# A change to a kernel

A Trainium2 kernel in Tile. Each change is traced through the code before it is run; then its result is given, and at the end why.

## The inputs

From the reference program:

~~~python
D_MODEL = 1024
BATCH = 1
SEQ = 256
DEPTH = 2
HEAD_DIM = 64
A_HEADS = 8
B_HEADS = 4
C_HEADS = 4
A_WIDTH = A_HEADS * HEAD_DIM
B_WIDTH = B_HEADS * HEAD_DIM
C_WIDTH = C_HEADS * HEAD_DIM
MIX_WIDTH = A_WIDTH + B_WIDTH + C_WIDTH
MOBA_BLOCK = 256
MOBA_TOPK = 3
MOBA_QCHUNK = 128
RET_CHUNK = 256
MLSTM_CHUNK = 128
PAD_MULT = 256
CONV_K = 4
RMS_EPS = 1e-6
HEAD_NORM_EPS = 1e-5
ROPE_BASE = 10000.0
SPLIT_SIZES = [A_WIDTH] * 4 + [B_WIDTH] * 4 + [C_WIDTH] * 5 + [C_HEADS, C_HEADS]
N_IN = sum(SPLIT_SIZES)
DEPTH_2 = 1
GRID_W = 64
D_MIX = D_MODEL
N_Q_HEADS = 8
N_KV_HEADS = 2
GQA_GROUP = N_Q_HEADS // N_KV_HEADS
ATTN_W = N_Q_HEADS * HEAD_DIM
KV_W = N_KV_HEADS * HEAD_DIM
LRU_W = D_MIX - ATTN_W
LRU_BLOCKS = 8
LRU_BW = LRU_W // LRU_BLOCKS
LRU_C = 8.0
CONV_W = 4
CONV_PAD_L = 2
ROPE_THETA = 10000.0
ROPE_HALF = HEAD_DIM // 2
Q_BLOCK = 128
N_EXPERTS = 32
TOP_K = 4
D_FF = D_MODEL
SWIGLU_ALPHA = 1.702
SWIGLU_LIMIT = 7.0
MOE_BLOCK = 256
NORM_EPS = 1e-5
def setup_inputs(seed=0):
    out = dict(first_inputs(seed))
    for name, value in second_inputs(seed + 1).items():
        if name != "x":
            out[name + "_2"] = value
    return out
def setup_inputs(seed=0):
    import zlib
    import numpy as np
    out = dict(_drawn_inputs(seed))
    spreads = {}
    factors = {'b_gate_2': 8.0, 'b_up_2': 24.172, 'b_down_2': 8.0}
    for name, (base, spread) in spreads.items():
        noise = np.random.default_rng([zlib.crc32(name.encode()), seed]).standard_normal(out[name].shape)
        drawn = base * np.exp(spread * noise) if base else spread * noise
        out[name] = __import__('jax').numpy.asarray(drawn.astype(out[name].dtype))
    for name, factor in factors.items():
        out[name] = (out[name] * factor).astype(out[name].dtype)
    return out
~~~

## The kernel

This version passes the check below. Parts that the changes do not touch are left out, as marked.

~~~python
from collections import deque
from contextlib import ExitStack
import numpy as np
import concourse.bass as bass
import concourse.tile as tile
from concourse import mybir
F32 = mybir.dt.float32
F32R = mybir.dt.float32r
I32 = mybir.dt.int32
AF = mybir.ActivationFunctionType
OP = mybir.AluOpType
AX = mybir.AxisListType
NEG = -1e30
CAP = 64
LOOK = 3
def _cols(v):
    return np.asarray(v).reshape(-1, 128).T
def _col_layout():
    at, off = {}, 0
# ... lines 20 to 22 left out
    ):
        at[name] = (off, n)
        off += n
    return at, off
COLS, NCOLS = _col_layout()
ROWS = {"final": (0, 1024), "final2": (1024, 1024), "gb0": (2048, 8), "gb1": (2056, 8), "qg": (2064, 64),
        "kg": (2128, 64), "br": (2192, 32)}
NROWS = 2224
CST = {}
def _constants():
# ... lines 33 to 35 left out
    def add(name, a):
        a = np.asarray(a, f).reshape(128, -1)
        CST[name] = (sum(b.shape[1] for b in parts), a.shape[1])
        parts.append(a)
    add("ident", np.eye(128))
    slopes = np.exp2(f(-8.0) * np.arange(1, 9, dtype=f) / f(8)).astype(f)
    def bias(q, k):
# ... lines 43 to 45 left out
    add("abias", np.concatenate([bias(p, p), bias(p + 128, np.arange(256))], axis=2))
    lg = np.log(f(1) - np.exp2(f(-5) - np.arange(4, dtype=f))).astype(f)
    def decay(k, q):
        d = q[None, :] - k[:, None]
        e = np.exp(lg[None, :, None] * np.maximum(d, 0)[:, None, :].astype(f)) * f(0.125)
        return np.where(d[:, None, :] >= 0, e, f(0))
    add("decay", np.concatenate([decay(p, np.arange(256)), decay(p + 128, p + 128)], axis=2))
    add("mask", np.concatenate([np.where(p[:, None] > p[None, :], f(1e30), f(0)), np.zeros((128, 128), f)], axis=1))
    pos = (np.arange(2)[None, :] * 128 + p[:, None]).astype(f)
    th = (f(1) / (f(10000.0) ** np.linspace(0, 1, 32, dtype=f))).astype(f)
    ang = pos[:, :, None] * th
# ... lines 57 to 60 left out
    add("ccos", np.concatenate([np.cos(a) for a in rc for _ in range(2)], axis=2))
    add("csin", np.concatenate([s * np.sin(a) for a in rc for s in (-1, 1)], axis=2))
    add("before", (p[:, None] < p[None, :]))
    add("slot", np.tile(np.arange(64), 2)[None, :] + np.zeros((128, 1)))
    add("owner", np.where(p[:, None] // 64 == p[None, :] // 64, p[:, None] % 32, -1))
# ... lines 66 to 69 left out
SEC2 = [("q", 0, 512), ("kv", 512, 256), ("lx", 768, 512), ("lg", 1280, 512)]
SPLIT2 = "AV VV AV VG AV AG AG AG VG AG VG VV AG AG VG VG VG VG VV AV AG AG VV VV".split()
def _prep(i):
    a = {k: np.asarray(v) for k, v in i.items()}
    z = {}
    def tiles(w, c, n):
        return np.ascontiguousarray(w[:, c:c + n].reshape(2, 4, 128, n).transpose(0, 2, 1, 3).reshape(2, 128, 4 * n))
    for l in range(2):
        for name, c, n in SEC1:
            z[f"w{l}_{name}"] = tiles(a["w_in"][l], c, n)
# ... lines 80 to 84 left out
        z[f"w2_{name}"] = tiles(w2[:, heads] if name == "q" else w2, c, n)
    for h in range(2):
        z[f"w2_o{h}"] = tiles(a["w_out_2"][0], 512 * h, 512)
    for name in ("w_gate_2", "w_up_2", "w_down_2"):
        w = a[name][0].reshape(32, 4, 2, 128, 1024).transpose(0, 1, 3, 2, 4)
        z[name] = np.ascontiguousarray(w).reshape(32, 4, 128, 2048)
    z["w_router"] = a["w_router_2"][0].reshape(8, 128, 32).transpose(1, 0, 2).reshape(128, 256)
    bd = np.zeros((128, 2, 2, 4, 128), np.float32)
    for g, name in enumerate(("lru_wa_2", "lru_wi_2")):
        w = a[name][0]
        for h in range(2):
            bd[64 * h:64 * h + 64, :, g, :, 64 * h:64 * h + 64] = w[:, h::2].transpose(2, 0, 1, 3)
# ... lines 97 to 104 stand in the diff
        c[:, COLS[name][0] + off:COLS[name][0] + off + v.shape[1]] = v
    for l in range(2):
        put(f"norm{l}", a["norm_w"][l])
        put(f"y{l}", a["ret_norm_w"][l])
        put(f"y{l}", a["mlstm_norm_w"][l], 2)
        put(f"cw{l}", a["conv_w"][l])
        put(f"cb{l}", a["conv_b"][l])
    put("n1g", a["norm1_g_2"][0])
    put("final", a["final_norm_w"])
    put("cw2", a["conv_w_2"][0])
    put("cb2", a["conv_b_2"][0])
    put("ba", a["lru_ba_2"][0])
# ... lines 117 to 125 left out
    z["x"] = np.ascontiguousarray(a["x"].reshape(2, 128, 1024).transpose(1, 0, 2))
# ... lines 127 to 132 left out
        if after is not None and after in self.chains:
# ... lines 134 to 155 left out
def _build(tc, T, out):
    nc = tc.nc
    V, S, G, PE = nc.vector, nc.scalar, nc.gpsimd, nc.tensor
    ctx = ExitStack()
    keep = ctx.enter_context(tc.tile_pool(name="keep", bufs=1))
    small = ctx.enter_context(tc.tile_pool(name="small", bufs=2))
    big = ctx.enter_context(tc.tile_pool(name="big", bufs=1))
    def slot(i, dt=F32):
        return big.tile([128, 2048], dt, name=f"s{i}")
    order, seq = [], []
    def sections(prefix, secs, pairs):
        for n, _, c in secs:
            for h in range(2):
                seq.extend([(len(order), 0), (len(order), 1)])
                order.append((f"{prefix}_{n}", h, c))
        at = {}
        for p in pairs:
            h = p // 4
            for c in range(2):
                if (c, h) not in at:
                    at[c, h] = len(order)
                    order.append((f"{prefix}_o{c}", h, 512))
                seq.append((at[c, h], p % 4 // 2))
# ... lines 179 to 186 left out
    def give(*slots):
        free.extend(slots)
        while free and nxt[0] < len(order):
            name, ix, n = order[nxt[0]]
            i = free.popleft()
            t = slot(i)
            m = 2 if nxt[0] == 0 else 4
            for o in range(0, 4, m):
                nc.sync.dma_start(t[:, o * n:(o + m) * n], T[name][ix][:, o * n:(o + m) * n])
            loaded[nxt[0]] = (t, i)
            nxt[0] += 1
    def release(i):
        give(loaded.pop(i)[1])
# ... lines 200 to 202 left out
    nc.scalar.dma_start(cst[:, :128], T["const"][:, CST["ident"][0]:CST["ident"][0] + 128])
    for hf in range(2):
        nc.sync.dma_start(x[:, hf, :], T["x"][:, hf, :])
    nc.scalar.dma_start(cols, T["cols"])
    ident, before, slots, owner = (cst[:, o:o + 128] for o in range(0, 512, 128))
    give(0, 1, 2, 3)
    one = keep.tile([128, 256], F32, name="one")
    V.memset(one, 1.0)
    rbc = keep.tile([128, 256], F32, name="rbc")
    def col(name, j, n=1):
        return cols[:, COLS[name][0] + j:COLS[name][0] + j + n]
    def load_const(d, name):
        o, n = CST[name]
        nc.sync.dma_start(d, T["const"][:, o:o + n])
    def load_row(d, name, q=None):
        o, n = ROWS[name]
        (q or nc.scalar).dma_start(d, T["rows"][0:1, o:o + n].to_broadcast([128, n]))
    def sm(name, *shape, dt=F32, bufs=None):
        return small.tile([128, *shape], dt, name=name, bufs=bufs or 2)
    def rsqrt(y, v, n, room=None):
        i, t = room or (sm("rs_i", 20, dt=I32)[:, :n], sm("rs_t", 20)[:, :n])
        V.tensor_scalar(i, v.bitcast(I32), 1, None, op0=OP.arith_shift_right)
        V.tensor_scalar(y.bitcast(I32), i, -1.0, float(0x5F3759DF), op0=OP.mult, op1=OP.add)
        for _ in range(3):
# ... lines 227 to 229 left out
    def rstd(y, ss, n, width, eps):
        v = sm("ms", 20)[:, :n]
        V.tensor_scalar(v, ss, 1.0 / width, eps, op0=OP.mult, op1=OP.add)
        rsqrt(y, v, n)
    def log1p(y, n):
        s, s2, p = (sm(f"l1_{k}", 8)[:, :n] for k in range(3))
        V.tensor_scalar(s, y, 2.0, None, op0=OP.add)
        V.reciprocal(s, s)
        V.tensor_tensor(s, s, y, op=OP.mult)
        V.tensor_tensor(s2, s, s, op=OP.mult)
# ... lines 240 to 242 left out
        V.scalar_tensor_tensor(p, p, 1.0, s, op0=OP.add, op1=OP.mult)
        V.tensor_scalar(p, p, 2.0, None, op0=OP.mult)
# ... lines 245 to 251 left out
    ps = p1.enter_context(tc.tile_pool(name="ps", bufs=1, space=bass.MemoryType.PSUM))
    mid = p1.enter_context(tc.tile_pool(name="mid", bufs=2))
    def bank(tag, bufs=1):
        return ps.tile([128, 512], F32, name=tag, bufs=bufs)
    npj = [0]
    def pj(s=None):
        npj[0] += 1
        return bank("pj" + (s or "ab"[(npj[0] - 1) // 2 % 2]), 2)
    def sc():
        return bank("sc", 2)
    def two(t):
        return t.rearrange("p (a b) -> p a b", a=2)
# ... lines 264 to 267 left out
    def split_chunk():
# ... lines 269 to 271 left out
        t = slot(4 + pos[0] % (LOOK + 1), F32R).rearrange("p (a k c) -> p a k c", a=2, k=2)
# ... lines 273 to 277 left out
        if eh == "A":
            S.activation(h, w, AF.Copy)
        else:
            V.tensor_copy(h, w)
        (V if el == "V" else G).tensor_tensor(lo, w, h.bitcast(F32), op=OP.subtract)
# ... lines 283 to 291 left out
    def mm3(d, ah, al, bh, bl, start, stop):
        PE.matmul(d, ah, bh, start=start, stop=False, skip_group_check=True)
        PE.matmul(d, ah, bl, start=False, stop=False, skip_group_check=True)
        PE.matmul(d, al, bh, start=False, stop=stop, skip_group_check=True)
    def sec_tok(a, n=512, s=None):
        t = [pj(s), pj(s)]
        for c in range(4):
            h, lo = next_chunk()
            for k in range(2):
                kt = 2 * c + k
                for hf in range(2):
                    q = slice(128 * hf, 128 * hf + 128)
                    mm3(t[hf][:, :n], a[0][:, kt, q], a[1][:, kt, q], h[:, k, :], lo[:, k, :], kt == 0, kt == 7)
                todo.turn()
        return t
    def sec_feat(a, s=None):
        t = [pj(s), pj(s)]
        for c in range(4):
            h, lo = next_chunk()
            for k in range(2):
                kt = 2 * c + k
                for fb in range(4):
                    f = slice(128 * fb, 128 * fb + 128)
                    d = t[fb // 2][:, 256 * (fb % 2):256 * (fb % 2) + 256]
                    mm3(d, h[:, k, f], lo[:, k, f], a[0][:, kt, :], a[1][:, kt, :], kt == 0 and fb % 2 == 0, kt == 7)
                todo.turn()
        return [two(v) for v in t]
    def split_T(t, dst, kt, g):
        S.activation(dst[0][:, kt, :], t, AF.Copy, scale=g)
        V.scalar_tensor_tensor(dst[1][:, kt, :], t, g, dst[0][:, kt, :].bitcast(F32), op0=OP.mult, op1=OP.subtract)
    def to_T(src, dst, kt, gain):
        t = two(bank("tr"))
        for i in range(2):
            for hf in range(2):
                PE.transpose(t[:, i, 128 * hf:128 * hf + 128], src(kt + i, hf), ident)
        for i in range(2):
            split_T(t[:, i, :], dst, kt + i, gain(kt + i) if gain else 1.0)
    def parts(i):
        return [slot(i + k, F32R).rearrange("p (k t) -> p k t", k=8) for k in range(2)]
    last = [None]
    def x_T(hf, t=None):
        if t is None:
            t = [two(bank("tr")), two(bank("pv")), two(sc()), two(sc())]
        for kt in range(8):
            last[0] = PE.transpose(t[kt // 2][:, kt % 2, 128 * hf:128 * hf + 128], x[:, hf, 128 * kt:128 * kt + 128], ident)
        return t
    def x_stats(eps, junk, bc=True, on_act=False):
        ss, r, rh = sm("ss", 2), sm("rr", 2), sm("rh", 2)
        for hf in range(2):
            sum_sq(ss[:, hf:hf + 1], x[:, hf, :], junk[:, hf, :], hf or on_act)
        rstd(r, ss, 2, 1024, eps)
        V.tensor_scalar(rh, r, 0.5, None, op0=OP.mult)
        if bc:
            spread(r)
        return r, rh
    def spread(r):
        def step():
            t = bank("tr")
            for hf in range(2):
                PE.matmul(t[:, 128 * hf:128 * hf + 128], r[:, hf:hf + 1].to_broadcast([128, 128]), ident, start=True, stop=True)
            S.activation(rbc, t[:, 0:256], AF.Copy)
        todo.add((3, step))
    def out_proj(yT, pairs):
        t = [[pj(), pj()] for _ in range(2)]
        for j, p in enumerate(pairs[:-1]):
            if j == 2:
                todo.flush()
            for c in range(2):
                h, lo = next_chunk()
                for k in range(2):
                    for hf in range(2):
                        q = slice(128 * hf, 128 * hf + 128)
# ... lines 364 to 367 left out
        for hf in range(2):
            q = slice(128 * hf, 128 * hf + 128)
# ... lines 370 to 373 left out
        for hf in range(2):
# ... lines 375 to 377 left out
    def silu2(dst, src):
        t = mid.tile([128, 512], F32, name="th")[:, :src.shape[-1]]
        S.activation(t, src, AF.Tanh, scale=0.5)
        V.scalar_tensor_tensor(dst, t, 1.0, src, op0=OP.add, op1=OP.mult)
    def gate2(dst, src, r):
        t = mid.tile([128, 512], F32, name="t2")[:, :src.shape[-1]]
        S.activation(t, src, AF.Copy, scale=r)
        silu2(dst, t)
    def head_norm(y, gate, dst):
        v, g = (u.rearrange("p a (h d) -> p (a h) d", d=64) for u in (y, gate))
        st = {}
        def centre():
            s1 = sm("hn1", 8)
            V.tensor_reduce(s1, v, axis=AX.X, op=OP.add)
            V.tensor_scalar(s1, s1, 1.0 / 64, None, op0=OP.mult)
            V.tensor_tensor(v, v, s1[:, :, None].to_broadcast([128, 8, 64]), op=OP.subtract)
            st["sq"] = mid.tile([128, 512], F32, name="t2")
            S.activation(st["sq"], y.rearrange("p a b -> p (a b)"), AF.Square)
        def scale():
# ... lines 397 to 400 left out
        def gated():
            V.scalar_tensor_tensor(dst, y, 0.5, gate, op0=OP.mult, op1=OP.mult)
        return [(1, centre), (2, scale), (3, gated)]
    s21, s22, s23 = slot(21), slot(22), slot(23)
    decay, mask = s23[:, 0:1536].rearrange("p (h q) -> p h q", h=4), s23[:, 1536:1792]
# ... lines 406 to 420 left out
    def hybrid(l, xt):
        hT, yT = parts(8), parts(10)
        for kt in range(8):
# ... lines 424 to 429 left out
        t13, t14, t15, t16, t17, t18 = (slot(i) for i in range(13, 19))
# ... lines 431 to 442 left out
        st = {}
# ... lines 444 to 561 left out
        def a_mix(hf):
            t = bank("pv")
# ... lines 564 to 566 left out
            q = sm("arec", 8)
            for g in range(2):
                V.reciprocal(q[:, 4 * g:4 * g + 4], st["sum", hf, g])
            g = heads(gA[:, hf, :])
            G.tensor_tensor(g, g, q[:, :, None].to_broadcast([128, 8, 64]), op=OP.mult)
            V.scalar_tensor_tensor(y[:, hf, 0:512], t, 0.5, gA[:, hf, :], op0=OP.mult, op1=OP.mult)
        V.memset(cv[:, :, :, 64:65], 1.0)
        t = sec_tok(hT)
        for hf in range(2):
            S.activation(cv[:, hf, :, 0:64], heads(t[hf][:, 0:256]), AF.Copy, scale=r[:, hf:hf + 1])
            S.activation(co[:, hf, :], t[hf][:, 256:512], AF.Tanh, scale=rh[:, hf:hf + 1])
        G.tensor_scalar(co, co, 0.5, 0.5, op0=OP.mult, op1=OP.add)
        t = sec_feat(hT)
        rb = rbc[:, None, :].to_broadcast([128, 2, 256])
# ... lines 581 to 584 left out
        t = sec_tok(hT, 264)
        gz = sm("gz", 2, 8)
        st["gz"] = gz
        for hf in range(2):
# ... lines 589 to 594 left out
        t = sec_tok(hT)
        todo.finish(c_conv)
        for hf in range(2):
            s, o = heads(t[hf]), heads(rt[:, hf, :])
            cs = rcos[:, None, 64 * hf:64 * hf + 64].to_broadcast([128, 8, 64])
            sn = rsin[:, None, 64 * hf:64 * hf + 64]
            r1 = mid.tile([128, 512], F32, name="t2")
            V.scalar_tensor_tensor(o, s, r[:, hf:hf + 1], cs, op0=OP.mult, op1=OP.mult)
            for a, b in ((0, 32), (32, 0)):
                V.scalar_tensor_tensor(heads(r1)[:, :, a:a + 32], s[:, :, b:b + 32], r[:, hf:hf + 1],
                                       sn[:, :, a:a + 32].to_broadcast([128, 8, 32]), op0=OP.mult, op1=OP.mult)
# ... lines 606 to 609 left out
        todo.add((2, c_last), after=c_sc)
        st["b_T"] = todo.add((3, lambda: b_T(0)), (1, lambda: b_T(1)))
        t = sec_tok(hT)
        for hf in range(2):
            S.activation(bv[:, hf, :], t[hf][:, 0:256], AF.Copy, scale=r[:, hf:hf + 1])
# ... lines 615 to 619 left out
        t = sec_feat(hT)
        for i in range(2):
            V.scalar_tensor_tensor(aq[:, 2 * i:2 * i + 2, :], t[i], 0.125, rb, op0=OP.mult, op1=OP.mult)
        t = sec_feat(hT)
# ... lines 624 to 629 left out
        t = sec_tok(hT)
        for hf in range(2):
            gate2(gA[:, hf, :], t[hf], r[:, hf:hf + 1])
        t = sec_tok(hT)
        todo.flush()
        for hf in range(2):
            S.activation(av[:, hf, :], t[hf], AF.Copy, scale=r[:, hf:hf + 1])
        todo.add((2, lambda: a_mix(0)), (1, lambda: a_mix(1)), (3, lambda: to_T(ysrc, yT, 0, None)), (1, lambda: to_T(ysrc, yT, 2, None)))
        out_proj(yT, PAIRS1)
    def mixer(xt):
        hT, yT = parts(8), parts(10)
        gain = sm("gain", 8, bufs=1)
        V.tensor_tensor(gain, col("n1g", 0, 8), col("final", 0, 8), op=OP.mult)
        for kt in range(8):
            split_T(xt[kt // 2][:, kt % 2, :], hT, kt, gain[:, kt:kt + 1])
        r = two_norms()
        y = two(slot(12))
        four = lambda v: v.rearrange("p (a b) -> p a b", a=4)
        flat = lambda v: v.rearrange("p a b -> p (a b)")
        t13, t14, t15, t16, t17, t18, t21, t22, t23 = (slot(i) for i in (13, 14, 15, 16, 17, 18, 21, 22, 23))
        cx, xc = four(t13[:, 0:1024]), four(t13[:, 1024:2048])
        pT = [t14[:, 1024 * k:1024 * k + 1024].rearrange("p (h q) -> p h q", h=8) for k in range(2)]
        aT, va = t15[:, 0:1280].rearrange("p (a b) -> p a b", a=5), two(t15[:, 1280:1536])
        ct, sn = (t15[:, o:o + 256].rearrange("p (j a d) -> p j a d", j=2, a=2) for o in (1536, 1792))
        gl = two(t16[:, 0:1024])
        hs = [four(t16[:, 1024:2048]), four(t18[:, 0:1024])]
        qk = two(t17[:, 0:1280])
        cc, cs = two(t17[:, 1280:1408]), two(t17[:, 1408:1536])
        la = [four(t18[:, 1024:2048]), four(t22[:, 1024:2048])]
        li = [four(t22[:, 0:1024]), four(t23[:, 0:1024])]
        lt = [four(t23[:, 1024:2048]), four(t17[:, 0:1024])]
        lw = t21.rearrange("p (d g b f) -> p d g b f", d=2, g=2, b=4)
        nc.scalar.dma_start(t21, T["lru_w"])
        load_const(flat(cc), "ccos")
        load_const(flat(cs), "csin")
        lam, hb = sm("lam", 3, 8, bufs=1), sm("hb", 2, 8, bufs=1)
        l, m4 = col("lam", 0, 8), lam[:, 1, :]
        V.scalar_tensor_tensor(lam[:, 0, :], l, -1.0, l, op0=OP.mult, op1=OP.max)
        S.activation(lam[:, 0, :], lam[:, 0, :], AF.Exp, scale=-1.0)
        p = log1p(lam[:, 0, :], 8)
        V.tensor_scalar(m4, l, -1.0, 0.0, op0=OP.mult, op1=OP.max)
        V.tensor_tensor(m4, m4, p, op=OP.add)
        V.tensor_scalar(m4, m4, 4.0, None, op0=OP.mult)
# ... lines 673 to 675 left out
        for j, g in enumerate(("qg", "kg")):
            gr = t17[:, 1536 + 64 * j:1600 + 64 * j]
            load_row(gr, g)
            G.tensor_tensor(ct[:, j], cc, gr[:, None, :].to_broadcast([128, 2, 64]), op=OP.mult)
            for c in range(0, 64, 16):
                o = c + 16 if c % 32 == 0 else c - 16
                G.tensor_tensor(sn[:, j, :, c:c + 16], cs[:, :, c:c + 16], gr[:, None, o:o + 16].to_broadcast([128, 2, 16]),
                                op=OP.mult)
        st = {}
        def conv(b):
            w = lambda j: col("cw2", 4 * j + b)
            V.tensor_scalar(xc[:, b, :], cx[:, b, :], w(2), col("cb2", b), op0=OP.mult, op1=OP.add)
            for j, d, c in ((0, slice(2, 256), slice(0, 254)), (1, slice(1, 256), slice(0, 255)), (3, slice(0, 255), slice(1, 256))):
                V.scalar_tensor_tensor(xc[:, b, d], cx[:, b, c], w(j), xc[:, b, d], op0=OP.mult, op1=OP.add)
        def gate_pre(d, b):
            t = two(pj("b"))
# ... lines 692 to 694 left out
            a, i, tt = la[d][:, b, :], li[d][:, b, :], lt[d][:, b, :]
            S.activation(a, t[:, 0, :], AF.Tanh, scale=0.5, bias=hb[:, 0, j:j + 1])
            S.activation(i, t[:, 1, :], AF.Tanh, scale=0.5, bias=hb[:, 1, j:j + 1])
            S.activation(tt, a, AF.Tanh, scale=lam[:, 1, j:j + 1], bias=lam[:, 1, j:j + 1])
            S.activation(a, a, AF.Exp, scale=lam[:, 2, j:j + 1], bias=lam[:, 2, j:j + 1])
        def scan_in(d):
            a, i, tt, q = flat(la[d]), flat(li[d]), flat(lt[d]), flat(hs[d])
            V.scalar_tensor_tensor(i, i, 1.0, flat(xc), op0=OP.add, op1=OP.mult)
            G.tensor_tensor(q, a, a, op=OP.mult)
            V.scalar_tensor_tensor(tt, q, 1.0, tt, op0=OP.add, op1=OP.mult)
            S.activation(tt, tt, AF.Sqrt, scale=0.25)
            (V if d else G).tensor_tensor(i, i, tt, op=OP.mult)
        def scan(d):
            for b in range(4):
                o = slice(None, None, -1) if d else slice(None)
                V.tensor_tensor_scan(hs[d][:, b, o], la[d][:, b, o], li[d][:, b, o], 0.0, OP.mult, OP.add)
        qn = sm("qn", 2, 10, bufs=1)
        def rope():
            v, (s1, o) = qk.rearrange("p a (h d) -> p a h d", d=64), (two(u[:, 0:1280]) for u in (flat(y), t14))
            ss, sq = sm("qs", 2, 10, bufs=1), t14[:, 1280:1920]
# ... lines 715 to 717 left out
            for hf in range(2):
                for j, h0, n in ((0, 0, 8), (1, 8, 2)):
                    h = slice(h0, h0 + n)
                    V.tensor_tensor(heads(s1[:, hf, :])[:, h, :], v[:, hf, h, :], ct[:, j, hf, :][:, None, :].to_broadcast([128, n, 64]),
# ... lines 722 to 724 left out
                    for b in range(2):
                        V.tensor_tensor(o4[:, :, :, b, :], v4[:, :, :, 1 - b, :], s4[:, None, :, b, :].to_broadcast([128, n, 2, 16]),
# ... lines 727 to 729 left out
            for hf in range(2):
                k = v[:, hf, 8:10, :]
                V.tensor_tensor(k, k, qn[:, hf, 8:10, None].to_broadcast([128, 2, 64]), op=OP.mult)
        def rope_T(blocks):
            t = bank("tr")
            for i, b in enumerate(blocks):
                for hf in range(2):
                    o = 256 * i + 128 * hf
                    PE.transpose(t[:, o:o + 128], qk[:, hf, 128 * b:128 * b + 128], ident)
            n = len(blocks)
            S.activation(aT[:, blocks[0]:blocks[0] + n, :], t[:, :256 * n].rearrange("p (a b) -> p a b", b=256), AF.Copy,
                         scale=0.125 if blocks[0] < 4 else 1.0)
        def scores(hf, g):
            pr = mid.tile([128, 4, 256], F32, name="apr")
            mx, su = sm("amx", 4), sm("asum", 4, bufs=4)
            st["pr", hf, g], st["sum", hf, g] = pr, su
            for b in range(2):
                t, p = sc(), slice(64 * b, 64 * b + 64)
# ... lines 748 to 750 left out
                V.tensor_reduce(mx[:, b::2], two(t), axis=AX.X, op=OP.max, negate=True)
                V.tensor_tensor(mx[:, b::2], mx[:, b::2], qn[:, hf, 4 * g + b:4 * g + 4:2], op=OP.mult)
                for i in range(2):
                    j = 2 * i + b
                    S.activation(pr[:, j, :], t[:, 256 * i:256 * i + 256], AF.Exp, bias=mx[:, j:j + 1],
                                 scale=qn[:, hf, 4 * g + j:4 * g + j + 1], accum_out=su[:, j:j + 1])
        def trans(hf, g, kb):
            t = bank("tr")
            for j in range(4):
                PE.transpose(t[:, 128 * j:128 * j + 128], st["pr", hf, g][:, j, 128 * kb:128 * kb + 128], ident)
# ... lines 761 to 763 left out
            else:
                S.activation(d, t, AF.Copy)
        def mixed(hf):
            t = bank("pv")
            q = sm("arec", 8)
            for g in range(2):
                V.reciprocal(q[:, 4 * g:4 * g + 4], st["sum", hf, g])
# ... lines 771 to 776 left out
            for b in range(2):
                V.tensor_tensor(heads(y[:, hf, 256 * b:256 * b + 256]), heads(t[:, 256 * b:256 * b + 256]),
                                q[:, b::2][:, :, None].to_broadcast([128, 4, 64]), op=OP.mult)
        def out_norm(c):
            ss, q = sm("oss", 2), sm(f"orr{c}", 2, bufs=1)
            jk = t13 if c else flat(mid.tile([128, 4, 256], F32, name="apr"))
# ... lines 783 to 785 left out
            st["norm", c] = q
        ysrc = lambda kt, hf: y[:, hf, 128 * kt:128 * kt + 128]
        og = lambda kt: col("og", kt)
        rb = rbc[:, None, :].to_broadcast([128, 2, 256])
        def s_lx():
            t = sec_feat(hT, "b")
            for i in range(2):
                V.tensor_tensor(cx[:, 2 * i:2 * i + 2, :], t[i], rb, op=OP.mult)
        def s_q():
            t = sec_tok(hT, s="b")
            for hf in range(2):
                S.activation(qk[:, hf, 0:512], t[hf], AF.Copy, scale=r[:, hf:hf + 1])
        def s_kv():
            t = sec_tok(hT, 256, "a")
            for hf in range(2):
                S.activation(qk[:, hf, 512:640], t[hf][:, 0:128], AF.Copy, scale=r[:, hf:hf + 1])
                S.activation(va[:, hf, :], t[hf][:, 128:256], AF.Copy, scale=r[:, hf:hf + 1])
        def s_lg():
            t = sec_tok(hT, s="a")
            for hf in range(2):
                g = gl[:, hf, :]
                u, z = (mid.tile([128, 512], F32, name=n) for n in ("t2", "th"))
                S.activation(z, t[hf], AF.Copy, scale=r[:, hf:hf + 1])
# ... lines 809 to 811 left out
                S.activation(u, u, AF.Tanh, scale=0.7978845608028654)
                V.scalar_tensor_tensor(g, u, 1.0, z, op0=OP.add, op1=OP.mult)
        def lru_out(hf):
            t = bank("pv")
            for b in range(4):
                PE.transpose(t[:, 128 * b:128 * b + 128], hs[0][:, b, 128 * hf:128 * hf + 128], ident)
# ... lines 818 to 826 left out
        for hf, order in ((0, ((0, 0), (0, 1), (1, 0), (1, 1))), (1, ((0, 0), (1, 0), (1, 1), (0, 1)))):
# ... lines 828 to 838 left out
            gate_pre(0, b)
        for b in range(4):
            gate_pre(1, b)
        scan_in(0)
        s_lg()
        scan(0)
        scan_in(1)
        scan(1)
        lru_add()
        lru_out(0)
        lru_out(1)
        out_norm(1)
# ... lines 851 to 857 stand in the diff
                w = [next_chunk(), next_chunk()]
                for hf in range(2):
                    q = slice(128 * hf, 128 * hf + 128)
                    for o in range(2):
                        h, lo = w[o]
                        for k in range(2):
                            mm3(t[o][hf], yT[0][:, p + k, q], yT[1][:, p + k, q], h[:, k, :], lo[:, k, :],
                                p + k == 4 * c, p + k == 4 * c + 3)
            for hf in range(2):
# ... lines 867 to 873 stand in the diff
        ss, v, q = (sm(n, 4, bufs=1) for n in ("ss4", "v4", "r4"))
        for hf in range(2):
            V.tensor_tensor(u[:, hf, :], x[:, hf, :], fg, op=OP.mult)
            S.activation(junk, x[:, hf, :], AF.Square, accum_out=ss[:, hf:hf + 1])
            S.activation(junk, u[:, hf, :], AF.Square, accum_out=ss[:, 2 + hf:3 + hf])
        V.tensor_scalar(v[:, 0:2], ss[:, 0:2], 1.0 / 1024, 1e-6, op0=OP.mult, op1=OP.add)
        V.tensor_scalar(v[:, 2:4], ss[:, 2:4], 1.0 / 1024, None, op0=OP.mult)
        V.scalar_tensor_tensor(v[:, 2:4], v[:, 0:2], 1e-5, v[:, 2:4], op0=OP.mult, op1=OP.add)
        rsqrt(q, v, 4)
        for hf in range(2):
            V.tensor_scalar(x[:, hf, :], u[:, hf, :], q[:, hf:hf + 1], None, op0=OP.mult)
        spread(q[:, 2:4])
        return q[:, 2:4]
    def busy(ins, n, t):
        with tc.issue_after(ins.ins) if ins else ExitStack():
            for _ in range(n):
                PE.matmul(t[:, 0:128], one[:, 0:128], one[:, 0:128], start=True, stop=True)
    for l in range(2):
        if not l:
            busy(None, 6, bank("pjb", 2))
        t = x_T(0)
        x_T(1, t)
        if not l:
            busy(last[0], 8, bank("pjb", 2))
        hybrid(l, t)
    t = x_T(0)
    x_T(1, t)
    mixer(t)
    p1.close()
# ... lines 903 to 931 stand in the diff
            t = two(tt[kt // 2])[:, kt % 2, :]
            if kt % 2:
                V.tensor_scalar(xT[:, kt, :], t, col("n2g", kt), None, op0=OP.mult)
# ... lines 935 to 949 stand in the diff
        for hf in range(2):
            V.scalar_tensor_tensor(lg[:, hf, 0:32], t[:, 32 * hf:32 * hf + 32], r[:, hf:hf + 1], br, op0=OP.mult, op1=OP.add)
            V.max(m8[:, hf, :], lg[:, hf, 0:32])
            V.tensor_copy(sel[:, hf, 0:4], m8[:, hf, 0:4])
            V.match_replace(mr[:, hf, :], sel[:, hf, :], lg[:, hf, :], 100.0 * NEG)
            V.tensor_tensor(mask[:, hf, :], mr[:, hf, 0:32], lg[:, hf, 0:32], op=OP.not_equal)
            V.tensor_scalar(nv[:, hf, 0:1], m8[:, hf, 0:1], -1.0, None, op0=OP.mult)
            S.activation(gates[:, hf, :], lg[:, hf, 0:32], AF.Exp, bias=nv[:, hf, 0:1])
            V.scalar_tensor_tensor(gates[:, hf, :], gates[:, hf, :], 1.0, mask[:, hf, :], op0=OP.mult, op1=OP.mult,
                                   accum_out=nv[:, hf, 1:2])
            V.reciprocal(nv[:, hf, 1:2], nv[:, hf, 1:2])
            V.tensor_scalar(gates[:, hf, :], gates[:, hf, :], nv[:, hf, 1:2], None, op0=OP.mult)
        t = bank("u")
        PE.matmul(t[:, 0:32], before, mask[:, 0, :], start=True, stop=True)
        PE.matmul(t[:, 32:64], one[:, 0:128], mask[:, 0, :], start=True, stop=False)
# ... lines 965 to 1005 stand in the diff
        for k in range(2):
            if k:
# ... lines 1008 to 1017 stand in the diff
            r = sm("rj", 2)
            V.tensor_scalar(r, rank[:, :, e], -64.0 * j, None, op0=OP.add)
# ... lines 1020 to 1170 stand in the diff
    for hf in range(2):
        r, i, q = (a[:, hf:hf + 1] for a in (rr, ri, rt))
        rsqrt(r, v[:, hf:hf + 1], 1, (i.bitcast(I32), q))
        a, b = xh[:, hf, 0:512], xh[:, hf, 512:1024]
        S.activation(a, a, AF.Copy, scale=r)
        V.tensor_scalar(b, b, r, None, op0=OP.mult)
        nc.sync.dma_start(out[0, 128 * hf:128 * hf + 128, :], xh[:, hf, :])
    ctx.close()
_OUTS = [((1, 256, 1024), "float32")]
def kernel(**inputs):
    import concourse.bacc as _bacc
    from concourse.bass_utils import run_bass_kernel_spmd as _run
    nc = _bacc.Bacc("TRN2", target_bir_lowering=False, num_devices=1)
    arrays = {f"in_{k}_dram": v for k, v in _prep(inputs).items()}
    args = {k[3:-5]: nc.dram_tensor(k, v.shape, mybir.dt.from_np(v.dtype), kind="ExternalInput").ap() for k, v in arrays.items()}
# ... lines 1186 to 1190 left out
~~~

## The check

Each version is built for the chip and then run in the instruction-level simulator with its race detector on. The run must end, and the outputs must be finite and agree with the reference within bounds. A version can fail by a data race, a semaphore race, a deadlock, NaN or inf, wrong values, a read of memory that it has not written, or a refusal by the build. The simulator fills memory that was never written with NaN and refuses most reads of bytes that still belong to an earlier tile. Tile gives a tile its slot at its first write; tiles of one tag take their slots in the order in which the code first writes them, while other ready work may be reordered; a deadlock over slots is found when the kernel is built.

## Change 1, to the kernel above

~~~diff
--- before.py
+++ after.py
@@ -97,8 +97,7 @@
     z["lru_w"] = bd.reshape(128, 2048)
     b = np.stack([a["b_gate_2"][0], a["b_up_2"][0]], axis=1).reshape(32, 2, 2, 512).transpose(2, 0, 1, 3)
     z["bias"] = np.stack([b, b], axis=1).reshape(128, 1024)
-    z["b_down"] = a["b_down_2"][0][:, :768].reshape(32, 3, 256).transpose(1, 0, 2).reshape(96, 256)
-    z["b_down_end"] = a["b_down_2"][0][:, 768:].reshape(32, 2, 128).transpose(1, 0, 2).reshape(64, 128)
+    z["b_down"] = a["b_down_2"][0]
     c = np.zeros((128, NCOLS), np.float32)
     def put(name, v, off=0):
         v = _cols(v)
@@ -851,7 +850,7 @@
         to_T(ysrc, yT, 4, og)
         to_T(ysrc, yT, 6, og)
         give(8, 9)
-        give(13, 15, 16, 17, 18, 21)
+        give(13, 14, 15, 16, 17, 18, 21)
         for c in (PAIRS2[0] // 4, PAIRS2[2] // 4):
             t = [[pj(), pj()] for _ in range(2)]
             for p in (4 * c, 4 * c + 2):
@@ -867,7 +866,7 @@
                 for o in range(2):
                     d = x[:, hf, 512 * o:512 * o + 512]
                     V.scalar_tensor_tensor(d, t[o][hf], st["norm", c][:, hf:hf + 1], d, op0=OP.mult, op1=OP.add)
-        give(4, 5, 6, 7)
+        give(4, 5, 6, 7, 10, 11)
     def two_norms():
         u, fg, junk = two(slot(12)), slot(23)[:, 0:1024], slot(23)[:, 1024:2048]
         load_row(fg, "final")
@@ -903,29 +902,29 @@
     ps = ctx.enter_context(tc.tile_pool(name="pm", bufs=1, space=bass.MemoryType.PSUM))
     ew = ctx.enter_context(tc.tile_pool(name="ew", bufs=1))
     bias = ew.tile([128, 1024], F32R, name="bias")
-    more_h = [ew.tile([128, 512], F32, name=f"more{j}") for j in range(3)]
-    nc.scalar.dma_start(rbc[0:96, :], T["b_down"])
     gates, rank = (sm(n, 2, 32, bufs=1) for n in ("gates", "rank"))
     count = small.tile([1, 32], I32, name="count", bufs=1)
-    xp = [slot(i, F32R).rearrange("p (a b) -> p a b", a=2) for i in (12, 23)]
-    t14 = slot(14)
+    t22, t23 = slot(22), slot(23)
+    xh = slot(12).rearrange("p (a b) -> p a b", a=2)
+    def yw(dt):
+        t = ew.tile([128, 1024], dt, name="yw")
+        return t[:, 0:512], t[:, 512:1024]
+    raw = ew.tile([128, 1024], F32, name="yw")
     def split_bias():
-        for k in range(2):
-            b, d = more_h[1 + k], bias[:, 512 * k:512 * k + 512]
-            nc.scalar.dma_start(b, T["bias"][:, 512 * k:512 * k + 512])
-            S.activation(d, b, AF.Copy)
-            for p in (slice(32, 64), slice(96, 128)):
-                V.tensor_tensor(d[p], b[p], d[p].bitcast(F32), op=OP.subtract)
+        S.activation(bias, raw, AF.Copy)
+        for p in (slice(32, 64), slice(96, 128)):
+            V.tensor_tensor(bias[p], raw[p], bias[p].bitcast(F32), op=OP.subtract)
     def router():
-        xT = slot(10).rearrange("p (k t) -> p k t", k=8)
-        wr, br = t14[:, 0:256], t14[:, 1536:1568]
-        lg, mr = (t14[:, o:o + 72].rearrange("p (a b) -> p a b", a=2) for o in (1568, 1640))
-        mask, m8, sel, nv = (t14[:, o:o + n].rearrange("p (a b) -> p a b", a=2)
-                             for o, n in ((1712, 64), (1776, 16), (1792, 16), (1808, 4)))
+        xT = t23.rearrange("p (k t) -> p k t", k=8)
+        wr, br = t22[:, 1024:1280], t22[:, 1280:1312]
+        lg, mr = (t22[:, o:o + 72].rearrange("p (a b) -> p a b", a=2) for o in (1312, 1384))
+        mask, m8, sel, nv = (t22[:, o:o + n].rearrange("p (a b) -> p a b", a=2)
+                             for o, n in ((1456, 64), (1520, 16), (1536, 16), (1552, 4)))
         nc.scalar.dma_start(wr, T["w_router"])
         load_row(br, "br")
-        r, _ = x_stats(1e-5, two(slot(22)), False, True)
-        tt = [bank(n) for n in ("pk", "tr", "st", "y")]
+        nc.scalar.dma_start(raw, T["bias"])
+        r, _ = x_stats(1e-5, xh, False, True)
+        tt = [bank(n) for n in ("a00", "a01", "a10", "a11")]
         x_T(0, [two(t) for t in tt])
         x_T(1, [two(t) for t in tt])
         for kt in range(8):
@@ -935,15 +934,13 @@
             else:
                 S.activation(xT[:, kt, :], t, AF.Copy, scale=col("n2g", kt))
         for hf in range(2):
-            S.activation(xp[0][:, hf, :], x[:, hf, :], AF.Copy, scale=r[:, hf:hf + 1])
-            V.scalar_tensor_tensor(xp[1][:, hf, :], x[:, hf, :], r[:, hf:hf + 1], xp[0][:, hf, :].bitcast(F32),
-                                   op0=OP.mult, op1=OP.subtract)
+            V.tensor_scalar(xh[:, hf, :], x[:, hf, :], r[:, hf:hf + 1], None, op0=OP.mult)
         t = bank("g")
         for hf in range(2):
             for kt in range(8):
                 ins = PE.matmul(t[:, 32 * hf:32 * hf + 32], xT[:, kt, 128 * hf:128 * hf + 128], wr.rearrange("p (k e) -> p k e", k=8)[:, kt, :],
                           start=kt == 0, stop=kt == 7)
-            busy(ins, 8 if hf else 4, bank("cb", 2))
+            busy(ins, 8 if hf else 4, bank("m2"))
         for k in range(4):
             V.memset(lg[:, :, 32 + k:33 + k], NEG * (k + 1))
             V.memset(sel[:, :, 4 + k:5 + k], NEG * (k + 1))
@@ -965,41 +962,22 @@
         PE.matmul(t[:, 32:64], before, mask[:, 1, :], start=False, stop=True)
         for hf in range(2):
             ins = PE.matmul(t[0:1, 64:96], one[:, 0:1], mask[:, hf, :], start=hf == 0, stop=hf == 1)
-        busy(ins, 4, bank("cb", 2))
+        busy(ins, 4, bank("m2"))
         V.scalar_tensor_tensor(rank, mask, -1000.0, t[:, 0:64].rearrange("p (a b) -> p a b", a=2), op0=OP.mult, op1=OP.add)
         V.tensor_scalar(rank, rank, 1000.0, None, op0=OP.add)
         V.tensor_copy(count, t[0:1, 64:96])
-    def last_bias():
-        t = bank("tr")
-        gx = ew.tile([128, 2, 96], F32, name="gx")
-        V.tensor_copy(gx.rearrange("p a (q e) -> p a q e", q=3), gates[:, :, None, :].to_broadcast([128, 2, 3, 32]))
-        for hf in range(2):
-            PE.transpose(t[0:96, 128 * hf:128 * hf + 128], gx[:, hf, :], ident)
-        V.tensor_copy(one[0:96, :], t[0:96, 0:256])
-        for q, w, o in ((0, rbc, 0), (1, rbc, 256), (2, rbc, 512), (0, b_down, 768), (1, b_down, 896)):
-            p, n = slice(32 * q, 32 * q + 32), w.shape[-1]
-            t = bank("cb", 2)
-            for hf in range(2):
-                PE.matmul(t[:, n * hf:n * hf + n], one[p, 128 * hf:128 * hf + 128], w[p, :], start=True, stop=True)
-            d = x[:, :, o:o + n]
-            V.tensor_tensor(d, d, two(t[:, 0:2 * n]), op=OP.add)
     router()
-    b_down = before[0:64, :]
-    nc.scalar.dma_start(b_down, T["b_down_end"])
+    b_down = t22[0:32, 1024:2048]
+    nc.scalar.dma_start(b_down, T["b_down"])
     gain = cols[:, COLS["n2g"][0]:COLS["n2g"][0] + 8]
-    xTs = [slot(i).rearrange("p (k n) -> p k n", k=8) for i in (22, 10)]
-    f11, f14 = slot(11), slot(14, F32R)
-    hid, th, hT, xTm = (f11[:, o:o + 512] for o in range(0, 2048, 512))
-    yp = [f14[:, o:o + 512] for o in (0, 512)]
-    hot = f14[:, 1024:1536].rearrange("p (a e s) -> p a e s", a=2, e=4)
-    back, hotm = f14[:, 1536:1792], f14[:, 1792:2048].rearrange("p (a s) -> p a s", a=2)
+    xTs = [t22[:, o:o + 1024].rearrange("p (k n) -> p k n", k=8) for o in (0, 1024)]
+    hid, th, hT, hTm = (t23[:, o:o + 512] for o in range(0, 2048, 512))
+    hot, hotm = ew.tile([128, 2, 2, 64], F32, name="hot"), ew.tile([128, 2, 128], F32R, name="hotm")
     rT, idr = ew.tile([32, 256], F32R, name="rT"), ew.tile([32, 32], F32R, name="idr")
     gp = ew.tile([128, 2, 32, 2], F32R, name="gp")
-    hT = hT.rearrange("p (c s t) -> p c s t", c=4, s=2)
-    xTm = xTm.rearrange("p (k n) -> p k n", k=8)
     def rank_rows():
         V.tensor_copy(idr, ident[0:32, 0:32])
-        t = bank("tr")
+        t = bank("m2")
         for hf in range(2):
             PE.transpose(t[0:32, 128 * hf:128 * hf + 128], rank[:, hf, :], ident)
         V.tensor_copy(rT, t[0:32, 0:256])
@@ -1008,10 +986,20 @@
                 V.tensor_tensor(gp[:, :, :, 1], gates, gp[:, :, :, 0].bitcast(F32), op=OP.subtract)
             else:
                 V.tensor_copy(gp[:, :, :, 0], gates)
+    total = [[bank(f"a{hf}{c}") for c in range(2)] for hf in range(2)]
+    def last_bias():
+        t, gT = bank("m1"), one[0:32, :]
+        for hf in range(2):
+            PE.transpose(t[0:32, 128 * hf:128 * hf + 128], gates[:, hf, :], ident)
+        V.tensor_copy(gT, t[0:32, 0:256])
+        for hf in range(2):
+            for c in range(2):
+                PE.matmul(total[hf][c], gT[:, 128 * hf:128 * hf + 128], b_down[:, 512 * c:512 * c + 512], start=True, stop=False,
+                          skip_group_check=True)
     def one_hots(b):
         for hf in range(2):
-            V.tensor_tensor(hot[:, hf], rank[:, hf, 4 * b:4 * b + 4, None].to_broadcast([128, 4, 64]),
-                            slots[:, None, 0:64].to_broadcast([128, 4, 64]), op=OP.is_equal)
+            V.tensor_tensor(hot[:, hf], rank[:, hf, 2 * b:2 * b + 2, None].to_broadcast([128, 2, 64]),
+                            slots[:, None, 0:64].to_broadcast([128, 2, 64]), op=OP.is_equal)
     def one_hot(e, j):
         r = rank[:, :, e]
         if j:
@@ -1020,151 +1008,138 @@
         for hf in range(2):
             V.tensor_scalar(hotm[:, hf, :], slots, r[:, hf:hf + 1], None, op0=OP.is_equal)
     def places(e, j):
-        one_hot(e, j)
-        t = bank("st")
+        t = bank("m2")
         PE.matmul(t[:, 0:256], idr[:, e:e + 1].to_broadcast([32, 128]), rT, start=True, stop=True)
         for hf in range(2):
             PE.matmul(t[:, 256:258], hotm[:, hf, :], gp[:, hf, e, :], start=hf == 0, stop=hf == 1)
-        g, gs = sm("gj", 1), sm("gs", 2)
+        k = "m" if j else ""
+        g, gs = (ew.tile([128, n], F32, name=m, bufs=2) for m, n in (("gj" + k, 1), ("gs", 2)))
+        back = ew.tile([128, 256], F32R, name="back" + k, bufs=1 if j else 2)
         V.tensor_copy(gs, t[:, 256:258])
         V.tensor_tensor(g, gs[:, 0:1], gs[:, 1:2], op=OP.add)
         V.tensor_scalar(back, t[:, 0:256], -64.0 * j, col("slotp", 0), op0=OP.add, op1=OP.is_equal)
-        return g
+        return g, back
     def pick(b, q):
-        t = two(bank("pk"))
-        for i in range(2):
-            kt = 2 * q + i
-            for hf in range(2):
-                for k in range(2):
-                    PE.matmul(t[:, i, :], xp[k][:, hf, 128 * kt:128 * kt + 128], hot[:, hf].rearrange("p e s -> p (e s)"),
-                              start=hf + k == 0, stop=hf + k == 2)
-        for i in range(2):
-            S.activation(xTs[b % 2][:, 2 * q + i, :], t[:, i, :], AF.Copy, scale=gain[:, 2 * q + i:2 * q + i + 1])
-    def pick_more(e, j):
+        t = bank("m1").rearrange("p (k n) -> p k n", k=4)
+        for i in range(4):
+            kt = 4 * q + i
+            for hf in range(2):
+                PE.matmul(t[:, i, :], xh[:, hf, 128 * kt:128 * kt + 128], hot[:, hf].rearrange("p e s -> p (e s)"), start=hf == 0, stop=hf == 1)
+        V.tensor_tensor(xTs[b % 2][:, 4 * q:4 * q + 4, :], t, gain[:, 4 * q:4 * q + 4, None].to_broadcast([128, 4, 128]), op=OP.mult)
+    def pick_more(e, j, xT):
         one_hot(e, j)
-        t = bank("tr").rearrange("p (k n) -> p k n", k=8)
+        t = bank("m1").rearrange("p (k n) -> p k n", k=8)
         for kt in range(8):
             for hf in range(2):
-                for k in range(2):
-                    PE.matmul(t[:, kt, :], xp[k][:, hf, 128 * kt:128 * kt + 128], hotm[:, hf, 0:64], start=hf + k == 0, stop=hf + k == 2)
-        V.tensor_tensor(xTm, t, gain[:, :, None].to_broadcast([128, 8, 64]), op=OP.mult)
-        return xTm
-    def product(t, a, w, mid=None, at=3):
+                PE.matmul(t[:, kt, :], xh[:, hf, 128 * kt:128 * kt + 128], hotm[:, hf, 0:64].bitcast(F32), start=hf == 0, stop=hf == 1)
+        xT = xT.rearrange("p (k n) -> p k n", k=8)
+        V.tensor_tensor(xT, t, gain[:, :, None].to_broadcast([128, 8, 64]), op=OP.mult)
+        return xT
+    def product(t, a, w, mid=None):
         for i in range(4):
-            if i == at and mid:
+            if i == 3 and mid:
                 mid()
             for k in range(2):
                 kt = 2 * i + k
                 for c in range(2):
                     o = 64 * c
-                    ins = PE.matmul(t[o:o + 64, :], a(kt), w[i][:, 1024 * k + 512 * c:1024 * k + 512 * c + 512],
-                              start=kt == 0, stop=kt == 7)
-                    last[0] = ins
-        return ins
-    def up(e, xT, w, label=None):
-        tt, own = [], ew.tile([128, 128], F32R, name="own")
-        V.tensor_scalar(own, owner, float(e), None, op0=OP.is_equal)
+                    last[0] = PE.matmul(t[o:o + 64, :], a(kt), w[i][:, 1024 * k + 512 * c:1024 * k + 512 * c + 512],
+                                        start=kt == 0, stop=kt == 7)
+    def up(own, xT, w, label=None):
+        tt = []
         for m, tag in ((0, "g"), (1, "u")):
             t = bank(tag)
             tt.append(t)
-            last[0] = product(t, xT, w[4 * m:4 * m + 4], mid=lambda: PE.matmul(t, own, bias[:, 512 * m:512 * m + 512], start=False, stop=False,
-                                                                     skip_group_check=True))
+            product(t, xT, w[4 * m:4 * m + 4], lambda: PE.matmul(t, own, bias[:, 512 * m:512 * m + 512], start=False, stop=False,
+                                                                 skip_group_check=True))
             if label and not m:
                 foresee(label, last[0])
         return tt
-    def gated(tt, gm, h):
-        V.tensor_scalar(gm, tt[0], 7.0, None, op0=OP.min)
-        S.activation(th, gm, AF.Tanh, scale=0.851)
-        V.scalar_tensor_tensor(gm, th, 1.0, gm, op0=OP.add, op1=OP.mult)
+    def gated(tt, h):
+        V.tensor_scalar(h, tt[0], 7.0, None, op0=OP.min)
+        S.activation(th, h, AF.Tanh, scale=0.851)
+        V.scalar_tensor_tensor(h, th, 1.0, h, op0=OP.add, op1=OP.mult)
         V.tensor_scalar(th, tt[1], 7.0, -7.0, op0=OP.min, op1=OP.max)
-        V.scalar_tensor_tensor(h, th, 1.0, gm, op0=OP.add, op1=OP.mult)
-    def down(h, w, g, label=None):
-        t = bank("tr")
+        V.scalar_tensor_tensor(h, th, 1.0, h, op0=OP.add, op1=OP.mult)
+    def turned(h, d):
+        t = bank("g").rearrange("p (c s t) -> p c s t", c=4, s=2)
+        d = d.rearrange("p (c s t) -> p c s t", c=4, s=2)
         for c in range(4):
-            PE.transpose(t[:, 128 * c:128 * c + 128], h[:, 128 * c:128 * c + 128], ident)
-        S.activation(hT, t.rearrange("p (c s t) -> p c s t", c=4, s=2), AF.Copy, scale=0.5)
-        t = bank("y")
-        mid = None
-        if label:
-            mid = lambda: foresee(label, last[0])
-        last[0] = product(t, lambda kt: hT[:, kt % 4, kt // 4, :], w[8:12], mid, 1)
+            PE.transpose(t[:, c].rearrange("p s t -> p (s t)"), h[:, 128 * c:128 * c + 128], ident)
+        S.activation(d[:, 0:2], t[:, 0:2], AF.Copy, scale=0.5)
+        V.tensor_scalar(d[:, 2:4], t[:, 2:4], 0.5, None, op0=OP.mult)
+        return lambda kt: d[:, kt % 4, kt // 4, :]
+    def down(a, w, g):
+        t = bank("u")
+        product(t, a, w[8:12])
+        yp = yw(F32R)
         S.activation(yp[0], t, AF.Copy, scale=g)
         V.scalar_tensor_tensor(yp[1], t, g, yp[0].bitcast(F32), op0=OP.mult, op1=OP.subtract)
-    def scatter(hf):
-        t = [bank("cb", 2) for _ in range(2)]
-        for k in range(2):
-            for c in range(2):
-                p = slice(64 * c, 64 * c + 64)
-                PE.matmul(t[c], back[p, 128 * hf:128 * hf + 128], yp[k][p, :], start=k == 0, stop=k == 1)
-        for c in range(2):
-            d = x[:, hf, 512 * c:512 * c + 512]
-            V.tensor_tensor(d, d, t[c], op=OP.add)
+        return yp
+    def scatter(back, yp, stop=False):
+        for hf in range(2):
+            for k in range(2):
+                for c in range(2):
+                    p = slice(64 * c, 64 * c + 64)
+                    PE.matmul(total[hf][c], back[p, 128 * hf:128 * hf + 128], yp[k][p, :], start=False, stop=stop and k == 1,
+                              skip_group_check=True)
     def foresee(label, ins):
         with tc.issue_after(ins.ins):
             tc.mark_branch_hint_location(label, hint="LikelyTaken", engines=[mybir.EngineType.PE])
-    def more_up(e, w, n, j):
-        with tc.If(n > CAP * j, label=f"up{e}_{j}"):
-            xT = pick_more(e, j)
-            gated(up(e, lambda kt: xT[:, kt, :], w), more_h[j - 1], more_h[j - 1])
+    def more(e, own, w, n, j):
+        with tc.If(n > CAP * j, label=f"more{e}_{j}"):
+            xT, hm = yw(F32)
+            xT = pick_more(e, j, xT)
+            t = up(own, lambda kt: xT[:, kt, :], w)
+            g, back = places(e, j)
+            gated(t, hm)
+            scatter(back, down(turned(hm, hTm), w, g))
             if j < 3:
-                more_up(e, w, n, j + 1)
-    def more_down(e, w, n, j):
-        with tc.If(n > CAP * j, label=f"down{e}_{j}"):
-            if j == 1:
-                scatter(0)
-                scatter(1)
-            g = places(e, j)
-            down(more_h[j - 1], w, g)
-            if j < 3:
-                with tc.If(n > CAP * (j + 1)):
-                    scatter(0)
-                    scatter(1)
-                more_down(e, w, n, j + 1)
+                more(e, own, w, n, j + 1)
     one_hots(0)
     rank_rows()
-    for q in range(4):
+    for q in range(2):
         pick(0, q)
     split_bias()
+    back = None
+    fr = t22[:, 0:1024]
     for e in range(32):
         i0 = nsec + 12 * e
         w = [loaded[i0 + k][0] for k in range(12)]
-        b, i = divmod(e, 4)
-        if not i and b < 7:
+        b, i = divmod(e, 2)
+        if not i and b < 15:
             one_hots(b + 1)
+        if e == 30:
+            load_row(fr, "final2")
+        own = ew.tile([128, 128], F32R, name="own")
+        V.tensor_scalar(own, owner, float(e), None, op0=OP.is_equal)
         xT = xTs[b % 2][:, :, 64 * i:64 * i + 64]
-        t = up(e, lambda kt: xT[:, kt, :], w, f"up{e}_1")
-        if e == 31:
-            busy(last[0], 4, bank("pk"))
-        gated(t, hid, hid)
+        t = up(own, lambda kt: xT[:, kt, :], w, f"more{e}_1")
+        gated(t, hid)
+        one_hot(e, 0)
+        if not e:
+            last_bias()
+        if b < 15:
+            pick(b + 1, i)
+        g, back, before_it = *places(e, 0), back
         if e:
-            scatter(0)
-        if b < 7:
-            pick(b + 1, i)
-        if e:
-            scatter(1)
-        if e == 6:
-            last_bias()
-        g = places(e, 0)
+            scatter(before_it, yp)
+        a = turned(hid, hT)
         n = nc.values_load(count[0:1, e:e + 1], min_val=0, max_val=256)
-        more_up(e, w, n, 1)
+        more(e, own, w, n, 1)
         for k in range(8):
             release(i0 + k)
-        down(hid, w, g, f"down{e}_1")
-        more_down(e, w, n, 1)
+        yp = down(a, w, g)
         for k in range(8, 12):
             release(i0 + k)
-    for hf in range(2):
-        scatter(hf)
-    t22, t23 = slot(22), slot(23)
-    xh = two(slot(12))
-    fr = t22[:, 0:1024]
+    scatter(back, yp, True)
     eps = t23[:, 1556:1557]
     V.memset(eps, 1e-5)
-    load_row(fr, "final2")
     junk, ss, v, rr, ri, rt = t23[:, 1024:1536], *(t23[:, o:o + 4] for o in range(1536, 1556, 4))
     for hf in range(2):
         for c in range(2):
             d, o = x[:, hf, 512 * c:512 * c + 512], ss[:, 2 * hf + c:2 * hf + c + 1]
+            V.tensor_tensor(d, d, total[hf][c], op=OP.add)
             S.activation(junk, d, AF.Square, accum_out=o)
             V.scalar_tensor_tensor(v[:, hf:hf + 1], o, 1.0 / 1024, v[:, hf:hf + 1] if c else eps, op0=OP.mult, op1=OP.add)
             G.tensor_tensor(xh[:, hf, 512 * c:512 * c + 512], d, fr[:, 512 * c:512 * c + 512], op=OP.mult)
~~~

### Trace

**1. Hunks in order.**
- `_prep`: `b_down` becomes a plain [32, 1024]; `b_down_end` goes.
- `mixer`: slot 14, later slots 10 and 11, join the weight ring.
- Setup: `more_h`, `xp` and `t14` go; `t22`, `t23`, `xh` (slot 12) and tag `yw` (bufs 1, [128, 1024]) come; router scratch moves to `t22[:, 1024:1556]`, `xT` to `t23`; transposes use banks `a00`..`a11`.
- `xh = x * r` in fp32; `busy` moves to bank `m2`.
- `b_down` goes to `t22[0:32, 1024:2048]`; `xTs` are the halves of `t22`; `hid, th, hT, hTm` are in `t23`; `hot` and `hotm` are new tiles.
- `total` takes the four `a` banks; `last_bias` opens them; batches hold 2 experts.
- `places`, `pick`, `pick_more`, `turned`, `down`, `scatter` and `more` are rewritten; `fr` loads at e = 30; `total` is added to `x` at the end.

**2. PSUM count.** Tags in `pm`: a00, a01, a10, a11, g, u, m1, m2, each one bank with bufs 1. Eight of eight.

**3. SBUF space.** `ew` in bytes per partition: bias 4096, yw 4096, hot 1024, hotm 1024, rT 1024, idr 128, gp 512, own 512, back 2048, backm 1024, sum 15488, plus six tiny slots for gj, gjm and gs. The pool `mid`, closed by `p1.close()`, held `th` 2×2048, `t2` 2×2048 and `apr` 2×4096, at least 16384 bytes, beside the same `keep`, `small` and `big`. `ew` is the smaller of the two.

**4. Given slots.** Is `t14` read after `give(13, 14, ...)`? It holds `pT` and rope scratch, both consumed by attention. `mixed` produces `y[:, hf, 0:512]` from `pT`; its call lies in omitted lines 818 to 838, ahead of the printed `give`. `yT = parts(10)` is last read by `mm3(t[o][hf], yT[0]...)`, above `give(4, 5, 6, 7, 10, 11)`. No later line calls `slot(10)`, `slot(11)` or `slot(14)`. The ring only grows, so `loaded[i0 + k]` stays filled.

**5. Router scratch.** wr 1024:1280, br 1280:1312, lg 1312:1384, mr 1384:1456, mask 1456:1520, m8 1520:1536, sel 1536:1552, nv 1552:1556: disjoint. `dma_start(b_down, ...)` overwrites them on partitions 0 to 31 after `router()`; the last read of `mask` is the `rank` line inside it, a write-after-read within one tile that Tile orders. `xh` serves as junk for `x_stats`, then is fully rewritten for both `hf`.

**6. The halves of `t22`.** Can `xTs[1]` destroy `b_down` early, or `fr` destroy `xTs[0]`?
- Before the loop: `pick(0, 0)` and `pick(0, 1)` fill `xTs[0]`, kt 0 to 3 and 4 to 7, [128, 4, 128] each.
- e = 0: `last_bias()` reads `b_down`, then `pick(1, 0)` writes columns 1024:1536. Reader first.
- e = 1: `pick(1, 1)` completes `xTs[1]`; e = 2 reads it at columns 0:64.
- e = 14 (b = 7): reads `xTs[1]`; `one_hots(8)` and `pick(8, 0)` fill `xTs[0]`, last read at e = 13.
- e = 29: last read of `xTs[0]`. e = 30: `load_row(fr, "final2")`; b = 15 reads `xTs[1]` and `if b < 15` stops picking.

Both suspicions fall to program order. `one_hots(15)` reads `rank[..., 30:32]`, in range.

**7. Tag `yw`, one slot.** Order of first writes: `raw` (router DMA, read by `split_bias`); in `more`, the F32 tile (`xT` read by `up`, `hm` read by `turned`), then `yw(F32R)` in `down`, read by `scatter`; then the outer `yp = down(a, w, g)`. That `yp` is read by `scatter(before_it, yp)` at e + 1, which stands above `more(e + 1, ...)`. Each tile's last reader precedes its successor's first write, so the slot has no cycle. Each half is written whole before it is read.

**8. Values kept across `more`.** The outer `a` lives in `hT`, the inner one in `hTm`. The outer `g` has tag `gj`, the inner `gjm`; `back` against `backm` likewise. In `g, back, before_it = *places(e, 0), back` the right side takes the old `back`; with bufs 2, `back` of e and of e − 1 coexist until the scatter. `hotm` is set by `one_hot(e, 0)` before the outer `places` and by `pick_more` before the inner one, which replaces the removed call. `own` is written once per e and read inside the branches before the next write.

**9. Banks g and u.** Outer: `up` writes g and u, `gated` reads both, `turned` retakes g, `more` retakes g and u after that evacuation, `down` retakes u. In `turned` ScalarE reads `t[:, 0:2]` and VectorE `t[:, 2:4]` of one bank. The Trainium skill, "PSUM — Partial Sum Buffer", counts two engines reading one bank and quadrant as a collision; both reads are of one tile, and Tile serializes such a pair. The index `d[:, kt % 4, kt // 4, :]` matches the product layout: chunk c, half s.

**10. The long accumulation in `total`.** The same page says a first matmul clears the written-bits of its bank and later ones add where bits are set. `last_bias` writes each bank with `start=True`, 128 partitions × 512 columns, so every bit is set; K = 32 on partitions 0 to 31 for both `gT` and `b_down`. All `scatter` matmuls use `start=False`, and none runs before `last_bias`: the first is in `more(0, ...)`, below it. No other `start=True` reaches an `a` bank; the router's `tt` tiles are evacuated into `xT` first. Count: experts 0 to 30 scatter at e + 1, expert 31 after the loop with `stop`, overflow rounds once each inside their branch. The sum is Σ gate·(y + b_down), added once to an `x` that the loop no longer changes.

**11. Row tiles on one bank.** Bank `a?1` is written from rows 0:32 by `last_bias` and from rows 64:128 by `scatter`. Can they overlap? The scatter waits on `yp`, which waits on ScalarE, which waits on the `down` product. That product lies inside or after the `If` block that follows `last_bias`, and the Trainium skill, "TensorE: Matmul & The Clock Gate", states that matmuls start and end in program order. Within `scatter`, c = 0 and c = 1 target different banks.

**12. Operands.** `pick` multiplies fp32 `xh` by fp32 `hot`; `pick_more` views `hotm` as F32, values 0 and 1. `scatter` pairs float32r `back` with float32r `yp`, both engine-written in that type. Each new VectorE `tensor_tensor` on PSUM (`pick`, the final add) has one PSUM input. The groups in `m1` run one after another, two matmuls each. `gT` overwrites `one[0:32]`, and the `busy` at e = 31, its only later reader, is removed. `eps`, `ss` and `v` reuse `hTm` columns after the last branch, with `v` written at c = 0 before c = 1 reads it.

**13. Weighing.** No step led to a fault. The riskiest new access is the accumulation into `total` across 32 experts and their branches, closed by `start=True` in `last_bias` at e = 0 ahead of every `scatter`; next is `b_down` sharing bytes with `xTs[1]`, closed by `last_bias()` preceding `pick(b + 1, i)`. What remains is the omitted code. The version is expected to pass.

Verdict before the run: it passes the check (chance of passing: 80 in 100).

### Result

The version passed the check. It also gave the right result on a Trainium2 chip.

## Why change 1 passed

A near version failed with a data race:

~~~text
PsumBankConflict: PSUM bank conflict (core 0): PE WRITE(a00_4104) and the earlier PE WRITE(a00_4104) both use PSUM bank 0, partitions 0-31, and nothing orders them: the earlier instruction is PE instruction #2800 and engine PE is only synchronized with PE instructions through #2795. PSUM collision: two Tensor Engine matmuls from different row tiles (stationary operands at SBUF partitions 0 and 32, tiling mode 32x128) write the same PSUM bank quadrant (partitions 0-127 and 0-127) without ordering. The PE array runs different row tiles of one tiling mode concurrently; on trn2 this is NRT error 1004 (PSUM_COLLISION) at 4 or more fp32 columns per matmul and silently wrong sums at 1-2 columns.
[cut]
~~~

From that version to this one (the hunks that bear on the fault; 2 others are left out):

~~~diff
--- before.py
+++ after.py
@@ -98,6 +98,5 @@
     b = np.stack([a["b_gate_2"][0], a["b_up_2"][0]], axis=1).reshape(32, 2, 2, 512).transpose(2, 0, 1, 3)
     z["bias"] = np.stack([b, b], axis=1).reshape(128, 1024)
-    z["b_down"] = a["b_down_2"][0][:, :768].reshape(32, 3, 256).transpose(1, 0, 2).reshape(96, 256)
-    z["b_down_end"] = a["b_down_2"][0][:, 768:].reshape(32, 2, 128).transpose(1, 0, 2).reshape(64, 128)
+    z["b_down"] = a["b_down_2"][0]
     c = np.zeros((128, NCOLS), np.float32)
     def put(name, v, off=0):
@@ -970,6 +968,6 @@
         V.tensor_copy(count, t[0:1, 64:96])
     router()
-    b_down = before[0:64, :]
-    nc.scalar.dma_start(b_down, T["b_down_end"])
+    b_down = t22[0:32, 1024:2048]
+    nc.scalar.dma_start(b_down, T["b_down"])
     gain = cols[:, COLS["n2g"][0]:COLS["n2g"][0] + 8]
     xTs = [t22[:, o:o + 1024].rearrange("p (k n) -> p k n", k=8) for o in (0, 1024)]
@@ -991,14 +989,11 @@
     total = [[bank(f"a{hf}{c}") for c in range(2)] for hf in range(2)]
     def last_bias():
-        t = bank("m1")
-        gx = ew.tile([128, 256], F32, name="backm")[:, 0:192].rearrange("p (a q) -> p a q", a=2)
-        V.tensor_copy(gx.rearrange("p a (q e) -> p a q e", q=3), gates[:, :, None, :].to_broadcast([128, 2, 3, 32]))
-        for hf in range(2):
-            PE.transpose(t[0:96, 128 * hf:128 * hf + 128], gx[:, hf, :], ident)
-        V.tensor_copy(one[0:96, :], t[0:96, 0:256])
-        for q, w, o in ((0, rbc, 0), (1, rbc, 256), (2, rbc, 512), (0, b_down, 768), (1, b_down, 896)):
-            p, n = slice(32 * q, 32 * q + 32), w.shape[-1]
-            for hf in range(2):
-                PE.matmul(total[hf][o // 512][:, o % 512:o % 512 + n], one[p, 128 * hf:128 * hf + 128], w[p, :], start=False, stop=False,
+        t, gT = bank("m1"), one[0:32, :]
+        for hf in range(2):
+            PE.transpose(t[0:32, 128 * hf:128 * hf + 128], gates[:, hf, :], ident)
+        V.tensor_copy(gT, t[0:32, 0:256])
+        for hf in range(2):
+            for c in range(2):
+                PE.matmul(total[hf][c], gT[:, 128 * hf:128 * hf + 128], b_down[:, 512 * c:512 * c + 512], start=True, stop=False,
                           skip_group_check=True)
     def one_hots(b):
@@ -1082,10 +1077,10 @@
         V.scalar_tensor_tensor(yp[1], t, g, yp[0].bitcast(F32), op0=OP.mult, op1=OP.subtract)
         return yp
-    def scatter(back, yp, start=False, stop=False):
+    def scatter(back, yp, stop=False):
         for hf in range(2):
             for k in range(2):
                 for c in range(2):
                     p = slice(64 * c, 64 * c + 64)
-                    PE.matmul(total[hf][c], back[p, 128 * hf:128 * hf + 128], yp[k][p, :], start=start and k == 0, stop=stop and k == 1,
+                    PE.matmul(total[hf][c], back[p, 128 * hf:128 * hf + 128], yp[k][p, :], start=False, stop=stop and k == 1,
                               skip_group_check=True)
     def foresee(label, ins):
@@ -1123,11 +1118,11 @@
         gated(t, hid)
         one_hot(e, 0)
+        if not e:
+            last_bias()
         if b < 15:
             pick(b + 1, i)
         g, back, before_it = *places(e, 0), back
         if e:
-            scatter(before_it, yp, e == 1)
-        if e == 6:
-            last_bias()
+            scatter(before_it, yp)
         a = turned(hid, hT)
         n = nc.values_load(count[0:1, e:e + 1], min_val=0, max_val=256)
~~~

The most exposed place is the set of `total` banks, which now take TensorE writes from several row tiles. The Trainium skill, "PSUM — Partial Sum Buffer", states the rule: different row tiles must not write one bank at once, and software has to order them. The message says the same.

In the near version `last_bias` looped over `p = slice(32 * q, 32 * q + 32)` and wrote `total[hf][o // 512]`. Offsets 0 and 256 both give bank index 0, so `one[0:32]` and `one[32:64]` were stationary for close matmuls into `a00`. That matches "SBUF partitions 0 and 32, tiling mode 32x128" on `a00_4104`.

The kernel before the change has the same loop, but there each trip took its own `t = bank("cb", 2)`, so no tile was written from two row tiles.

This version keeps `gT = one[0:32, :]` and `b_down = t22[0:32, 1024:2048]`: every bias matmul uses rows 0:32, one matmul per bank. `scatter` later writes these banks from rows 0:64 or 64:128, fixed per bank by `c`, and only after waiting on `yp`, which follows a later matmul product. `start=True` under `if not e: last_bias()` opens all four banks before any `scatter`, which moving the call makes necessary, and the call stands above the `pick` that overwrites `b_down`.

The trace in hindsight. Step 11 decided it, with steps 6 and 10: it tested row tiles on the `total` banks and closed the pair through the wait on `yp`. That all of `last_bias` sits on rows 0:32, which is what separates this version from the near one, stands in step 10 ("K = 32 on partitions 0 to 31"); step 11 names it only for bank `a?1`.

Step 12 is false in "the `busy` at e = 31, its only later reader": in the kernel before the change `last_bias` also read `one[p, ...]` after overwriting it, so there were two readers; here that read is of `gT` itself, and the conclusion stands.

Step 4 rested on left-out lines for the call of `mixed`; the pass settles that doubt.

To carry over. When matmuls that used separate PSUM tiles are redirected into one shared accumulation bank, list the start partition of each stationary operand per bank. Writes from different row tiles of one tiling mode to the same PSUM bank quadrant need a wait or an explicit drain between them, and the opening `start=True` matmul must come before every adder.
